# A change to a kernel

A Trainium2 kernel in raw Bass. Each change is traced through the code before it is run; then its result is given, and at the end why.

## The inputs

From the reference program:

~~~python
D_MODEL = 1024
BATCH = 1
SEQ = 256
DEPTH = 1
GRID_W = 64
CTX_LEN = 256
BLK = 128
WINDOW = 128
ROPE_BASE = 10000.0
EPS = 1e-6
NEG = -1e30
A_HEADS = 8
A_KV = 2
A_DH = 64
B_GROUPS = 4
B_DG = 64
B_CHUNK = 128
C_HEADS = 4
C_DQ = 32
C_DV = 64
D_MIX = A_HEADS * A_DH + B_GROUPS * B_DG + C_HEADS * C_DV
OFF_AQ = 0
OFF_AK = OFF_AQ + A_HEADS * A_DH
OFF_AV = OFF_AK + A_KV * A_DH
OFF_BU = OFF_AV + A_KV * A_DH
OFF_BV = OFF_BU + B_GROUPS * B_DG
OFF_CQ = OFF_BV + B_GROUPS * B_DG
OFF_CK = OFF_CQ + C_HEADS * 2 * C_DQ
OFF_CV = OFF_CK + C_HEADS * 2 * C_DQ
D_IN = OFF_CV + C_HEADS * C_DV
MOE_GROUPS = 4
MOE_PER_GROUP = 4
N_EXPERTS = MOE_GROUPS * MOE_PER_GROUP
MOE_TOPK = 2
D_EXPERT = 512
DEPTH_2 = 2
HEAD_DIM = 64
ROPE_DIM = HEAD_DIM // 4
ROPE_THETA = 500000.0
Q_BLOCK = 128
NEG_INF = -1e30
RMS_EPS = 1e-6
NSA_HEADS = 4
NSA_CMP_LEN = 32
NSA_CMP_STRIDE = 16
NSA_CMP_HIDDEN = 128
NSA_SEL_LEN = 64
NSA_SEL_TOPK = 16
NSA_WINDOW = 512
NSA_FORCE_SCORE = 1e4
FOX_HEADS = 6
def setup_inputs(seed=0):
    out = dict(first_inputs(seed))
    for name, value in second_inputs(seed + 1).items():
        if name != "x":
            out[name + "_2"] = value
    return out
def setup_inputs(seed=0):
    import zlib
    import numpy as np
    out = dict(_drawn_inputs(seed))
    spreads = {}
    factors = {'b_ada': 6.269,
     'g_mix': 8.0,
     'sink': 8.0,
     'bs_tok': 8.0,
     'g_tok': 8.0,
     'lam_q1': 64.0,
     'lam_k1': 8.0,
     'lam_q2': 8.0,
     'lam_k2': 8.0,
     'g_sub': 64.0,
     'g_ffn': 8.0,
     'b_rg': 8.0,
     'b_re': 27.483,
     'g_final': 106.017,
     'norm_g_2': 10.852,
     'nsa_cmp_pe_2': 64.0,
     'ada_b_2': 5.283,
     'nsa_cmp_w1_2': 3.788,
     'nsa_cmp_w2_2': 3.224,
     'fox_f_bias_2': 3.517}
    for name, (base, spread) in spreads.items():
        noise = np.random.default_rng([zlib.crc32(name.encode()), seed]).standard_normal(out[name].shape)
        drawn = base * np.exp(spread * noise) if base else spread * noise
        out[name] = jnp.asarray(drawn.astype(out[name].dtype))
    for name, factor in factors.items():
        out[name] = (out[name] * factor).astype(out[name].dtype)
    return out
~~~

## The kernel

This version passes the check below. Parts that the changes do not touch are left out, as marked.

~~~python
from contextlib import ExitStack
import numpy as np
import concourse.bass as bass
from concourse import mybir
F32 = mybir.dt.float32
F32R = mybir.dt.float32r
BF16 = mybir.dt.bfloat16
ACT = mybir.ActivationFunctionType
ALU = mybir.AluOpType
AX = mybir.AxisListType
P = 128
S = 256
NT = S // P
D = 1024
DC = D // P
UNIT = 2048
RING = 3
# ... lines 18 to 32 left out
FFN_GROUPS = FF // GW
NSA_H, DIL_H, FOX_H, HD = 4, 6, 6, 64
# ... lines 35 to 45 left out
T_SCALED = {0, 1, 2, 6, 7, 11, 12, 13}
NTB = len(T_COLS)
B1_UNITS = 12
MOE_UNITS = 3 * MOE_GROUPS
FFN_UNITS = 3 * FFN_GROUPS
MIX_UNITS = QKV // 256 + 2 + 3 * D // 256 + 3 + 4
LAYER_UNITS = 2 * FFN_UNITS + MIX_UNITS
LAYER0 = B1_UNITS + MOE_UNITS
# ... lines 54 to 60 left out
    at, n = {}, 0
    for name, width in fields:
        at[name] = slice(n, n + width)
# ... lines 64 to 70 left out
class Signal:
    def __init__(self, sem, per=1):
        self.sem, self.per = sem, per
        self.up = (sem, 1)
    def at(self, k=0, layer=0):
        return self.sem, layer * self.per + (k + 1)
def bass_network(nc, W, AD, x_in, ctx_in, s1_in, s2_in, k1_in, masks_in, gf_in, out):
    with ExitStack() as ctx:
# ... lines 79 to 82 left out
        def sig(name, per=1):
            return Signal(sem(name), per)
# ... lines 85 to 90 left out
        xn = sb("xn", [P, NT, D])
        hhi = sb("hhi", [P, DC, S], F32R)
        hlo = sb("hlo", [P, DC, S], F32R)
# ... lines 94 to 102 left out
        mod1 = sb("mod1", [P, 4 * B1_HALVES])
        modc = sb("modc", [P, 16])
        mod2 = sb("mod2", [P, 4 * B2_HALVES])
        modl = sb("modl", [P, 72])
        am = sb("am", [P, 8])
        am2 = sb("am2", [P, 8])
# ... lines 109 to 115 left out
        PS = ctx.enter_context(nc.psum_tensor("PS", [P, 8, 512], F32))
        ident, ones, tri = k1[:, K1["id"]], k1[:, K1["ones"]], k1[:, K1["tri"]]
        def z(a, n):
            return Z[:, a:a + n]
        ntmp = z(0, 1024).rearrange("p (b n) -> p b n", b=2)
# ... lines 121 to 148 left out
        hi_ready, lo_ready, unit_used = sem("hi_ready"), sem("lo_ready"), sem("unit_used")
# ... lines 150 to 159 left out
        def load(sp, c, e=0, first=False):
# ... lines 161 to 163 left out
            src = W[c] if isinstance(e, int) and e == 0 else W[bass.ds(u, 1)].rearrange("o p n -> p (o n)")
            sp.dma_start(raw[:, c % RING], src).then_inc(landed[c % RING], 16)
        def conv_hi(act, c, e=0):
            s = c % RING
            act.wait_ge(landed[s], e * 16 + 16 * (c // RING + 1))
            if not (isinstance(e, int) and c + 3 * e < RING):
                act.wait_ge(unit_used, e * 3 + (c - RING + 1))
            nc.scalar.activation(whi[:, s], raw[:, s], ACT.Copy).then_inc(hi_ready, 1)
        def conv_lo(dve, c, e=0):
            s = c % RING
            dve.wait_ge(hi_ready, e * 3 + (c + 1))
            nc.vector.tensor_tensor(wlo[:, s], raw[:, s], whi[:, s].bitcast(F32), ALU.subtract).then_inc(lo_ready, 1)
# ... lines 176 to 178 left out
        def load_half(sp, v, e=0):
            for i in range(2):
# ... lines 181 to 184 left out
                src = AD[2 * v + i] if isinstance(e, int) else AD[bass.ds(e * 4 + (2 * v + i), 1)].rearrange(
                    "o p n -> p (o n)")
                sp.dma_start(ada[:, i], src).then_inc(ada_landed[i], 16)
# ... lines 188 to 205 left out
        def half_sum(pe, v, bank, e=0):
# ... lines 207 to 214 left out
        def half_out(dve, v, bank, e=0):
            dve.wait_ge(ada_sum.sem, e * 2 + (v - PE_HALVES + 1))
            b0 = S1["bada"].start
            if isinstance(e, int):
                dst = mod1[:, 4 * v:4 * v + 4] if v < B1_HALVES else mod2[:, 4 * (v - B1_HALVES):4 * (v - B1_HALVES) + 4]
                bias = s1[:, b0 + 4 * v:b0 + 4 * v + 4]
            else:
                dst = mod2[:, bass.ds(e * 8 + 4 * (v - B1_HALVES), 4)]
                bias = s1[:, bass.ds(e * 8 + (b0 + 4 * v), 4)]
            nc.vector.tensor_tensor(dst, PS[:, bank, 0:4], bias, ALU.add).then_inc(*ada_out.up)
# ... lines 225 to 228 left out
        def project(u, xh, xl, bank, tiles=range(NT), lo_at=None):
            wh, wl = (w.rearrange("p (k n) -> p k n", k=DC) for w in u)
            for t in tiles:
                for k in range(DC):
                    if lo_at and t == 0 and k % 2 == 0:
                        nc.tensor.wait_ge(*lo_at[k // 2])
                    ins = mm3(PS[:, bank, t * 256:(t + 1) * 256], xh[:, k, t * P:(t + 1) * P], xl[:, k, t * P:(t + 1) * P],
                              wh[:, k], wl[:, k], k == 0, k == DC - 1)
            return ins
        def rows_product(u, kk, xh, xl, bank, start, stop, check=False, tiles=range(NT)):
            wh, wl = (w.rearrange("p (k n) -> p k n", k=2)[:, kk] for w in u)
            for t in tiles:
                for half in range(2):
                    ins = mm3(PS[:, bank + 2 * t + half], xh[:, t * P:(t + 1) * P], xl[:, t * P:(t + 1) * P],
# ... lines 243 to 255 stand in the diff
                    act.wait_ge(*x_at[t])
                nc.scalar.activation(dst[:, t], src[:, t], ACT.Square, scale=D ** -0.5,
                                     accum_out=st[:, t:t + 1]).then_inc(*N.ss.up)
                if t == 0:
                    act.wait_ge(*N.rstd.at(2 * k, l))
                    nc.scalar.activation(dst[:, 0], src[:, 0], ACT.Copy, scale=st[:, 4:5]).then_inc(*N.xa.up)
        def norm_pool(pool, N, k, l):
            for t in range(NT):
                pool.wait_ge(*N.ss.at(2 * k + t, l))
                nc.gpsimd.tensor_tensor(st[:, 2 + t:3 + t], st[:, t:t + 1], k1[:, K1["eps"]][:, 0:1], ALU.add)
                pool.drain()
                nc.gpsimd.tensor_tensor(st[:, 4 + t:5 + t], st[:, 2 + t:3 + t], k1[:, K1["half"]][:, 0:1],
                                        ALU.pow).then_inc(*N.rstd.up)
        def norm_dve(dve, N, k, l, src, dst):
            dve.wait_ge(*N.rstd.at(2 * k + 1, l))
            nc.vector.tensor_scalar(dst[:, 1], src[:, 1], st[:, 5:6], None, ALU.mult).then_inc(*N.xd.up)
        def turn(pe, done, src, bank, n):
            for c in range(n):
                for t in range(NT):
                    o = (c % 2) * 256 + t * P
                    ins = nc.tensor.transpose(PS[:, bank + c // 2, o:o + P], src[:, t, c * P:(c + 1) * P], ident)
# ... lines 277 to 285 stand in the diff
                act.wait_ge(*N.turned.at(4 * k + b, l))
                for c in range(2):
# ... lines 288 to 304 stand in the diff
        def split_act(act, turned, hi_sig, base, n, l):
            for b in range(n):
                act.wait_ge(*turned.at(base + b, l))
                nc.scalar.activation(hhi[:, 2 * b:2 * b + 2].rearrange("p c n -> p (c n)"), PS[:, b],
                                     ACT.Copy).then_inc(*hi_sig.up)
        def split_dve(dve, hi_sig, lo_sig, base, n, l):
            for b in range(n):
                dve.wait_ge(*hi_sig.at(base + b, l))
                nc.vector.tensor_tensor(hlo[:, 2 * b:2 * b + 2].rearrange("p c n -> p (c n)"), PS[:, b],
                                        hhi[:, 2 * b:2 * b + 2].bitcast(F32).rearrange("p c n -> p (c n)"),
                                        ALU.subtract).then_inc(*lo_sig.up)
        def gate_dve(dve, N, src, factor):
            nc.vector.tensor_scalar(gcol[:, :], src, factor, None, ALU.mult).then_inc(*N.gcol.up)
        def gate_pool(pool, N, k, l):
            pool.wait_ge(*N.gcol.at(k, l))
            nc.gpsimd.tensor_tensor(diag, mid(ident, [P, DC, P]), bc(gcol[:, :], [P, DC, P]), ALU.mult).then_inc(*N.diag.up)
        def gate_pe(pe, N, k, l, bank):
            pe.wait_ge(*N.diag.at(k, l))
            for c in range(DC):
                o = (c % 4) * P
                ins = nc.tensor.matmul(PS[:, bank + c // 4, o:o + P], ones, diag[:, c], start=True, stop=True)
            ins.then_inc(*N.row_mm.up)
        def gate_act(act, N, k, l, bank):
            act.wait_ge(*N.row_mm.at(k, l))
            nc.scalar.activation(row[:, :], PS[:, bank:bank + 2].rearrange("p b n -> p (b n)"), ACT.Copy).then_inc(*N.row.up)
        def residual(dve, done, y_at):
            for t in range(NT):
# ... lines 332 to 335 left out
                nc.vector.tensor_tensor(xs[:, t], xs[:, t], ytmp[:, t], ALU.add).then_inc(*done.up)
        def at_gate(c0, g):
            return c0 + (3 * g - 1 if g else 0)
        def pe_gate_up(pe, g, c0, E0, h0, e=0, lo_at=None):
# ... lines 340 to 349 left out
        def pe_down(pe, g, c, E0, h0, e=0):
# ... lines 351 to 369 left out
        def act_silu(act, g, c0, E0, h0, moe, e=0):
            p = 2 * (g % 2)
            act.wait_ge(unit_used, (E0 + e * 2) * 3 + (at_gate(c0, g) + 2))
# ... lines 373 to 375 left out
        def act_hi(act, g, c_down, E0, h0, e=0):
# ... lines 377 to 393 left out
        def hidden_pe(pe, n, c0, E0, h0, moe, row_at, lo_at=None):
# ... lines 395 to 401 left out
            def body(g, e):
                if moe:
                    pe.wait_ge(ada_out.sem, e * 2 + (EARLY_HALVES - PE_HALVES - 2 + g))
                pe_gate_up(pe, g, c0, E0, h0, e)
# ... lines 406 to 408 left out
                pe_down(pe, g - 1, at_gate(c0, g) + 2, E0, h0, e)
            hidden_loop(pe, n, body)
            last_down(pe, n - 1, c0 + 3 * n - 1, E0, h0)
            if moe:
                half_sum(pe, N_HALVES - 1, 0)
        def hidden_act(act, n, c0, E0, h0, moe):
            def body(g, e):
                c = at_gate(c0, g)
                conv_hi(act, c + RING, E0 + e * 2)
                act_silu(act, g, c0, E0, h0, moe, e)
                conv_hi(act, c + 1 + RING, E0 + e * 2)
                act_hi(act, g, c - 1, E0, h0, e)
                conv_hi(act, c + 2 + RING, E0 + e * 2)
            conv_hi(act, c0 + RING, E0)
            if moe:
                gates_act(act)
            act_silu(act, 0, c0, E0, h0, moe)
# ... lines 426 to 432 stand in the diff
                conv_lo(dve, c + RING, E0 + e * 2)
                if moe:
                    half_steps(dve, v, 0, e)
                dve_h(dve, g, h0, moe, e)
                conv_lo(dve, c + 1 + RING, E0 + e * 2)
# ... lines 438 to 441 left out
                conv_lo(dve, c + 2 + RING, E0 + e * 2)
            conv_lo(dve, c0 + RING, E0)
            dve_h(dve, 0, h0, moe)
            conv_lo(dve, c0 + 1 + RING, E0)
            dve_lo(dve, 0, h0)
# ... lines 447 to 453 stand in the diff
            sig(f"b1_{n}") for n in ("scores", "negmax", "exp", "p_turned", "pt_out", "pv", "o_out"))
        sink_sum, sink_exp, lam_sum, lam_exp, gelu_done, var_done, vn_scale, vn_done, gm_mm, yb_done, yc_var, yc_scale = (
            sig(n) for n in ("sink_sum", "sink_exp", "lam_sum", "lam_exp", "gelu_done", "var_done", "vn_scale", "vn_done",
                             "gm_mm", "yb_done", "yc_var", "yc_scale"))
        y1_turned, y1_hi, y1_lo, y1_half = sig("y1_turned"), sig("y1_hi"), sig("y1_lo"), sig("y1_half")
        def out_product(pe, c, e, half_done):
            for w in range(4):
                u = unit(pe, c + w, e)
                for tiles in ((0, 1),) if w < 3 else ((0,), (1,)):
                    for kk in range(2):
                        ins = rows_product(u, kk, hhi[:, 2 * w + kk], hlo[:, 2 * w + kk], 4, w + kk == 0, w + kk == 4, False, tiles)
# ... lines 465 to 467 left out
        router_hi, router_lo, logits, route_d, route_a, gates_done, gt_mm, gt_out, gb_mm, gb_out = (
            sig(n) for n in ("router_hi", "router_lo", "logits", "route_d", "route_a", "gates_done", "gt_mm", "gt_out",
                             "gb_mm", "gb_out"))
        cond_done = sig("cond_done")
        xc_tok = z(0, 2048).rearrange("p (t n) -> p t n", t=2)
        crow = z(2048, 2048)
        xcn = z(4096, 2048).rearrange("p (t n) -> p t n", t=2)
        zhi, zlo = zr[:, 0], zr[:, 1]
# ... lines 476 to 481 left out
        for u_, (_, c_) in enumerate(IN_UNITS):
# ... lines 483 to 543 left out
        def route_dve(dve):
# ... lines 545 to 589 left out
            nc.vector.tensor_tensor(a[5], a[5], a[8], ALU.add)
# ... lines 591 to 594 left out
        def route_act(act):
            for i, (src, dst) in enumerate(((96, 104), (188, 190))):
                n = 8 if i == 0 else 2
                act.wait_ge(*route_d.at(i))
                nc.scalar.activation(sm[:, dst:dst + n], sm[:, src:src + n], ACT.Exp).then_inc(*route_a.up)
        s_code = k1[:, K1["code"]][:, 0:4]
        def pe_block1(pe):
            pe.wait_ge(small_in, 32)
            pe.wait_ge(*cond_done.at(0))
            for v in range(PE_HALVES):
                if v >= 2:
                    pe.wait_ge(*ada_rows_out.at(v - 2))
                for i in range(2):
                    pe.wait_ge(ada_landed[i], 16 * (v + 1))
                    for k in range(4):
                        n = 4 * i + k
                        ins = nc.tensor.matmul(PS[0:2, 6 + v % 2, :], cs[:, n:16:8], ada[:, i, 512 * k:512 * k + 512],
                                               start=n == 0, stop=n == 7)
                    ins.then_inc(ada_used_pe, 1)
            norm_pe(pe, N1, 0, 0, xn, 0)
            pe.wait_ge(*ada_rows_out.at(PE_HALVES - 1))
            for c in range(16):
                ins = nc.tensor.transpose(PS[:, 6, 2 * c:2 * c + 2], crow[0:2, c * P:(c + 1) * P], ident[0:2, 0:2])
            ins.then_inc(*ada_cols.up)
            pe.wait_ge(*mod_ready.at(0))
            norm_pe(pe, N1, 1, 0, xcn, 4)
            pe.wait_ge(*N1.lo.at(7))
            for u in range(8):
                both = unit(pe, u)
                for src in ("c", "x"):
                    if (u, src) not in FILL:
                        continue
                    f = FILL[u, src]
                    if f >= 6:
                        pe.wait_ge(*proj_out.at(f - 6))
                    xh, xl = (hhi, hlo) if src == "x" else (zhi, zlo)
                    project(both, xh, xl, f % 6).then_inc(unit_used if src == "x" else proj_mm.sem, 1)
# ... lines 632 to 635 left out
            for i, (src, _, _) in enumerate(TURNS):
# ... lines 637 to 642 left out
                for t in range(NT):
                    ins = nc.tensor.transpose(PS[:, i % 4, t * P:(t + 1) * P], src[:, t], ident)
# ... lines 645 to 655 left out
            for i in range(PASSES + 2):
                if i < PASSES:
                    q, k, _ = a_scores(i)
# ... lines 659 to 663 left out
                if 1 <= i <= PASSES:
# ... lines 665 to 668 left out
                    for c in range(4):
                        ins = nc.tensor.transpose(PS[:, 2 + p % 2, c * P:(c + 1) * P], pr[:, p % 2, c * P:(c + 1) * P], ident)
# ... lines 671 to 686 left out
            turn(pe, y1_turned, xn, 0, DC)
            gate_pe(pe, N1, 0, 0, 4)
            pe.wait_ge(*N1.row.at(0))
            pe.wait_ge(*ada_out.at(EARLY_HALVES - 2 - PE_HALVES))
            pe.wait_ge(*y1_lo.at(3))
            out_product(pe, 8, 0, y1_half)
            norm_pe(pe, N1, 2, 0, xn, 4)
            gate_pe(pe, N1, 1, 0, 2)
            pe.wait_ge(*N1.lo.at(11))
            pe.wait_ge(*router_lo.at(0))
            for t in range(NT):
                for k in range(DC):
                    ts = slice(t * P, (t + 1) * P)
                    ins = mm3(PS[:, 6, 32 * t:32 * t + 20], hhi[:, k, ts], hlo[:, k, ts], rh[:, k], rl[:, k], k == 0, k == DC - 1)
            ins.then_inc(*logits.up)
            hidden_pe(pe, MOE_GROUPS, B1_UNITS, 0, 0, True, N1.row.at(1))
        def act_block1(act):
# ... lines 704 to 708 left out
            act.wait_ge(x_landed, 32)
            norm_act(act, N1, 0, 0, xs, xn)
            norm_act_ctx(act)
            for v in range(PE_HALVES):
                act.wait_ge(ada_used_pe, 2 * v + 2)
                nc.scalar.activation(crow[0:2, 512 * v:512 * v + 512], PS[0:2, 6 + v % 2, :], ACT.Copy).then_inc(*ada_rows_out.up)
            spread_act(act, N1, 0, 0, hhi, mod1[:, 0:8], 0, am)
            spread_act(act, N1, 1, 0, zhi, modc[:, 0:8], 4, am2)
            for u in range(RING):
                conv_hi(act, u)
            for u in range(8):
                for src in ("c", "x"):
                    if (u, src) in FILL:
                        if src == "c":
# ... lines 723 to 727 left out
                        nc.scalar.activation(dst, PS[:, FILL[u, src] % 6].rearrange("p (t n) -> p t n", t=2),
                                             ACT.Copy).then_inc(*proj_out.up)
                conv_hi(act, u + RING)
# ... lines 731 to 733 left out
            for i, (_, dst, scale) in enumerate(TURNS):
                act.wait_ge(*t1_mm.at(i))
                nc.scalar.activation(dst, PS[:, i % 4, 0:256], ACT.Copy, scale=scale).then_inc(*t1_out.up)
            act.wait_ge(*lam_sum.at(0))
            nc.scalar.activation(lexp, lsum, ACT.Exp).then_inc(*lam_exp.up)
            for i in range(PASSES + 1):
                if i < PASSES:
# ... lines 741 to 743 left out
                    bias = nms[:, i:i + 1] if i < 16 else nm1[:, i:i + 1]
                    nc.scalar.activation(pr[:, i % 2], PS[:, i % 2], ACT.Exp, bias=bias,
# ... lines 746 to 752 left out
                if i in (8, 16):
                    t = i // 8 - 1
                    act.wait_ge(*sink_sum.at(t))
# ... lines 756 to 768 stand in the diff
        def norm_stats(act, x_at):
            for t in range(NT):
                act.wait_ge(*x_at[t])
                nc.scalar.activation(xn[:, t], xs[:, t], ACT.Square, scale=D ** -0.5,
                                     accum_out=st[:, t:t + 1]).then_inc(*N3.ss.up)
        def pool_block1(pool):
            nc.gpsimd.memset(zb[:, :], 0.0)
            pool.wait_ge(small_in, 32)
            nc.gpsimd.tensor_copy(idb[:, :], ident).then_inc(*const_made.up)
            norm_pool(pool, N1, 0, 0)
            pool.wait_ge(*N1.xa.at(0))
            pool.wait_ge(*N1.xd.at(0))
            norm_pool(pool, N1, 1, 0)
# ... lines 782 to 819 left out
            norm_pool(pool, N3, 0, 0)
        def dve_block1(dve):
# ... lines 822 to 831 left out
            nc.vector.tensor_reduce(lsum, lt, AX.X, ALU.add).then_inc(*lam_sum.up)
            norm_dve(dve, N1, 0, 0, xs, xn)
            norm_dve(dve, N1, 1, 0, xc_tok, xcn)
            dve.wait_ge(*ada_cols.at(0))
            cols = PS[:, 6, 0:32].rearrange("p (c s) -> p s c", s=2)
            b0 = S1["bada"].start
            nc.vector.tensor_tensor(mod1[:, 0:16], cols[:, 0], s1[:, b0:b0 + 16], ALU.add)
            nc.vector.tensor_tensor(modc[:, :], cols[:, 1], s1[:, b0:b0 + 16], ALU.add).then_inc(*mod_ready.up)
            dve.drain()
            factors_dve(dve, N1, mod1[:, 8:16], s1[:, S1["gmix"]], am)
            factors_dve(dve, N1, modc[:, 8:16], s1[:, S1["gmix"]], am2)
            spread_dve(dve, N1, 0, 0, hhi, hlo, mod1[:, 0:8], 0, am)
            spread_dve(dve, N1, 1, 0, zhi, zlo, modc[:, 0:8], 4, am2)
            for u in range(RING):
                conv_lo(dve, u)
            for u in range(8):
                conv_lo(dve, u + RING)
                if u >= 3:
                    half_out(dve, u + 1, 6 + (u + 1) % 2)
# ... lines 851 to 855 left out
            for t in range(NT):
                v4 = pj[:, t, OFF_BV:OFF_CQ].rearrange("p (g n) -> p g n", g=4)
                nc.vector.tensor_reduce(vstat[:, 16 + 4 * t:20 + 4 * t], v4, AX.X, ALU.add)
# ... lines 859 to 861 left out
            sq = xn[:, :, 0:256]
            for t in range(NT):
                v4 = pj[:, t, OFF_BV:OFF_CQ].rearrange("p (g n) -> p g n", g=4)
                nc.vector.tensor_tensor(v4, v4, bc(vstat[:, 16 + 4 * t:20 + 4 * t], [P, 4, 64]), ALU.add)
# ... lines 866 to 868 left out
            for t in range(NT):
                nc.vector.tensor_reduce(vstat[:, 4 * t:4 * t + 4], sq[:, t].rearrange("p (g n) -> p g n", g=4), AX.X, ALU.add)
            dve.drain()
            nc.vector.tensor_scalar(vstat[:, 0:8], vstat[:, 0:8], 1.0 / B_D, EPS, ALU.mult, ALU.add).then_inc(*var_done.up)
# ... lines 873 to 892 left out
            def finish(f):
# ... lines 894 to 922 left out
                nc.vector.tensor_scalar(vstat[:, 0:4], vstat[:, 0:4], 1.0 / C_V, EPS, ALU.mult, ALU.add).then_inc(*yc_var.up)
# ... lines 924 to 928 left out
            for i in range(PASSES + 3):
# ... lines 930 to 936 left out
                if i in (7, 15):
                    dve.drain()
                    t = i // 8
                    nc.vector.tensor_tensor(stmp[:, 8 * t:8 * t + 8], s1[:, S1["sink"]], nms[:, 8 * t:8 * t + 8],
                                            ALU.add).then_inc(*sink_sum.up)
# ... lines 942 to 947 left out
                    half_steps(dve, v, 0)
                    half_steps(dve, v, 1)
# ... lines 950 to 956 stand in the diff
            gate_dve(dve, N1, mod1[:, 40:48], 1.0)
# ... lines 958 to 963 stand in the diff
            conv_lo(dve, B1_UNITS + 3 * MOE_GROUPS - 1 + RING, 0)
            final_norm(dve, 0, xs, N2.x_new)
        def final_norm(dve, k, dst, done):
            dve.wait_ge(gf_landed, 16 * (k + 1))
            for t in range(NT):
                dve.wait_ge(*N3.rstd.at(2 * k + t))
                nc.vector.scalar_tensor_tensor(dst[:, t], xs[:, t], st[:, 4 + t:5 + t], gfin, ALU.mult,
                                               ALU.mult).then_inc(*done.up)
        N2 = Norm("n2", 3)
# ... lines 973 to 978 left out
        B = {n: sig(n, per) for n, per in names.items()}
        PASSES2 = 20
        FILL_BANK = (4, 5, 6, 4, 5)
# ... lines 982 to 1000 left out
        G += [xn[:, :, 768:1024], oc_part.rearrange("p (t n) -> p t n", t=2)]
        ATT_GATES = {3 * (h // 2) + h % 2: (5 + h // 2, h % 2) for h in range(14)}
        FF0, QK0 = LAYER0, LAYER0 + FFN_UNITS
# ... lines 1004 to 1006 left out
        WO0, FF1 = BR0 + 3, QK0 + MIX_UNITS
# ... lines 1008 to 1016 left out
                return tb[r, T_DQ + h // 2], tb[r, T_DK + h // 2], 1 + h // 2, C_DV + 64 * h
            return tb[r, T_FQ + h // 2], tb[r, T_FK + h // 2], 0, C_FV + 64 * h
        def y_slot(first, n):
            return xn[:, :, first:first + 64 * n].rearrange("p t (h n) -> p h t n", h=n)
        def pe_norm2(pe, k, l):
            norm_pe(pe, N2, k, l, xn, 4)
            gate_pe(pe, N2, k, l, 2)
        def lo_at(k, l):
            return [N2.lo.at(4 * k + b, l) for b in range(4)]
        def pe_layer(pe, l):
            E0 = l * (LAYER_UNITS // RING)
            pe_norm2(pe, 0, l)
            hidden_pe(pe, FFN_GROUPS, FF0, E0, l * (2 * FFN_GROUPS) + MOE_GROUPS, False, N2.row.at(0, l), lo_at(0, l))
            pe_norm2(pe, 1, l)
            for j in range(3):
                if j == 2:
                    pe.wait_ge(*N2.row.at(1, l))
                project(unit(pe, QK0 + j, E0), hhi, hlo, j, lo_at=None if j else lo_at(1, l)).then_inc(unit_used, 1)
            with pe.Fori(0, 3) as i:
                for j in range(3):
                    pe.wait_ge(B["q_out"].sem, l * 12 + i * 3 + (j + 1))
                    project(unit(pe, QK0 + 3 + j, E0 + i), hhi, hlo, j).then_inc(unit_used, 1)
            def gate_unit(f, bank, tile=None):
                ins = project(unit(pe, CG[f], E0), hhi, hlo, bank, range(NT) if tile is None else (tile,))
# ... lines 1041 to 1044 left out
            for i, b in enumerate(ORDER2):
# ... lines 1046 to 1074 left out
            nc.tensor.transpose(PS[:, 2, 0:P], hidt, ident).then_inc(*B["hid_turned"].up)
# ... lines 1076 to 1102 left out
            for i in range(PASSES2 + 2):
                if i < PASSES2:
                    q, k, mk, _ = pass2(i)
# ... lines 1106 to 1124 left out
                if i >= 2:
# ... lines 1126 to 1131 left out
                    bank, slot, v = FILL_BANK[p // 4], (p % 4) * 2, pass2(p)[3]
# ... lines 1133 to 1144 left out
            turn(pe, B["y2_turned"], xn, 0, 6)
            pe.wait_ge(*B["y2_lo"].at(2, l))
            u = unit(pe, BR0, E0)
            for kk in range(2):
                ins = rows_product(u, kk, hhi[:, kk], hlo[:, kk], 4, kk == 0, kk == 1)
            ins.then_inc(unit_used, 1)
            u = unit(pe, BR0 + 1, E0)
            rows_product(u, 0, hhi[:, 2], hlo[:, 2], 0, True, True).then_inc(*B["dil_mm"].up)
            pe.wait_ge(*B["br_out"].at(0, l))
            rows_product(u, 1, hhi[:, 3], hlo[:, 3], 4, True, False).then_inc(unit_used, 1)
            u = unit(pe, BR0 + 2, E0)
            for kk in range(2):
                ins = rows_product(u, kk, hhi[:, 4 + kk], hlo[:, 4 + kk], 4, False, kk == 1)
            ins.then_inc(unit_used, 1)
            pe.wait_ge(*B["br_out"].at(2, l))
            turn(pe, B["y2_turned"], mg, 0, DC)
            pe.wait_ge(*B["y2_lo"].at(6, l))
# ... lines 1162 to 1176 stand in the diff
                    nc.scalar.activation(qj[:, :, bass.ds(i * 768 + j * 256, 256)], PS[:, j].rearrange("p (t n) -> p t n", t=2),
                                         ACT.Copy).then_inc(*B["q_out"].up)
                    conv_hi(act, QK0 + j + RING, E0 + i)
            def gate_out(f, bank, conv=True):
                act.wait_ge(unit_used, E0 * 3 + (CG[f] + 1))
                nc.scalar.activation(G[f], PS[:, bank].rearrange("p (t n) -> p t n", t=2), ACT.Copy).then_inc(*B["m_out"].up)
                if conv:
                    conv_hi(act, CG[f] + RING, E0)
            act.wait_ge(*B["fox_abs"].at(0, l))
            nc.scalar.activation(ge.rearrange("p (t n) -> p t n", t=2), qj[:, :, C_G:C_F], ACT.Exp, scale=-1.0)
            nc.scalar.activation(fe, fe, ACT.Exp, scale=-1.0)
            act.drain()
            nc.scalar.activation(fe, fe, ACT.Ln, bias=1.0).then_inc(*B["fox_ln"].up)
            def turned_out(a, b):
                for i in range(a, b, 2):
                    act.wait_ge(*B["tb_mm"].at(i, l))
                    k = ORDER2[i]
                    nc.scalar.activation(tb[:, k], PS[:, i % 4, 0:256], ACT.Copy,
                                         scale=HD ** -0.5 if k in T_SCALED else 1.0).then_inc(*B["tb_act"].up)
            conv_hi(act, CG[0] + RING, E0)
            turned_out(0, 6)
            conv_hi(act, CG[1] + RING, E0)
# ... lines 1199 to 1215 left out
            for i in range(PASSES2 + 1):
                if i < PASSES2:
# ... lines 1218 to 1220 left out
                    for t in range(NT):
                        n = 2 * i + t
                        o = slice(256 * t, 256 * t + P * (t + 1))
                        ins = nc.scalar.activation(pr2[:, i % 2, o], PS[:, i % 2, o], ACT.Exp, bias=nm2[:, n:n + 1],
# ... lines 1225 to 1235 left out
                if done[1]:
                    conv_hi(act, CG[done[0]] + RING, E0)
# ... lines 1238 to 1242 left out
                    ins = nc.scalar.activation(G[f], G[f], ACT.Sigmoid)
                ins.then_inc(*B["sig_done"].up)
            split_act(act, B["y2_turned"], B["y2_hi"], 0, 3, l)
# ... lines 1246 to 1255 stand in the diff
                    gate_pool(pool, N2, k, l)
                norm_pool(pool, N2, k, l)
                if k == 0:
                    gate_pool(pool, N2, k, l)
                if k == 1:
                    nc.gpsimd.memset(cb, 0.0)
                    nc.gpsimd.memset(fl, 0.0)
                    nc.gpsimd.memset(ct, 0.0)
                    nc.gpsimd.memset(hidt, 0.0)
                    nc.gpsimd.memset(fr, 1.0).then_inc(*B["zeroed"].up)
        def dve_norm2(dve, k, l):
            norm_dve(dve, N2, k, l, xs, xn)
            spread_dve(dve, N2, k, l, hhi, hlo, modl[:, 24 * k:24 * k + 8], 4, am)
        def dve_prepare(dve, k, l):
            factors_dve(dve, N2, modl[:, 24 * k + 8:24 * k + 16], s2[:, S2["ng"]][:, 8 * k:8 * k + 8], am)
            gate_dve(dve, N2, modl[:, 24 * k + 16:24 * k + 24], 1.0 if k == 1 else 0.5)
        def dve_layer(dve, l):
            E0 = l * (LAYER_UNITS // RING)
            dve.drain()
            nc.vector.tensor_copy(modl[:, :], mod2[:, bass.ds(l * 72, 72)])
            nc.vector.tensor_copy(s2[:, :].unsqueeze(1), s2_all[:, bass.ds(l, 1)])
            dve.drain()
            dve_prepare(dve, 0, l)
            dve_norm2(dve, 0, l)
# ... lines 1280 to 1287 stand in the diff
            dve.wait_ge(*B["q_out"].at(11, l))
            x = qj[:, :, 0:N_ROT * HD].rearrange("p t (h r) -> p t h r", r=HD)
            c, s_ = (k1[:, K1[n]].rearrange("p (t n) -> p t n", t=2).unsqueeze(2).to_broadcast([P, 2, N_ROT, 8])
# ... lines 1291 to 1293 left out
            nc.vector.tensor_tensor(fz2, qj[:, :, C_F:C_F + 6], mid(s2[:, S2["fb"]], [P, 2, 6]), ALU.add)
# ... lines 1295 to 1301 left out
            nc.vector.tensor_scalar(ge, ge, 1.0, None, ALU.add)
            dve.drain()
            nc.vector.reciprocal(ge, ge)
            nc.vector.tensor_copy(fl[0:6], bc(ident[0:6, 0:6], [6, 6, 256]))
            conv_lo(dve, CG[0] + RING, E0)
# ... lines 1307 to 1426 left out
            for g in range(3):
                bank, o = (6, 256 * g) if g < 2 else (4, 0)
# ... lines 1429 to 1437 left out
            nc.vector.tensor_tensor(dp[0], dp[0], dp[1], ALU.add)
            dve.drain()
            nc.vector.tensor_tensor(y_slot(256, 2), dp[0].rearrange("p (h t n) -> p h t n", h=2, t=2),
                                    dp[2].rearrange("p (h t n) -> p h t n", h=2, t=2), ALU.add).then_inc(*B["y2_made"].up)
            split_dve(dve, B["y2_hi"], B["y2_lo"], 0, 3, l)
            def branch(b, bank, dst):
                dve.wait_ge(*B["sig_done"].at(b, l))
                for j in range(4):
                    cols = slice(256 * (j % 2), 256 * (j % 2) + 256)
                    ins = nc.vector.tensor_tensor(dst[:, :, 256 * j:256 * j + 256], PS[:, bank + j // 2:bank + 4:2, cols],
                                                  G[4 * b + j], ALU.mult)
                if b:
                    dve.drain()
                    ins = nc.vector.tensor_tensor(mg, mg, dst, ALU.add)
# ... lines 1452 to 1454 left out
            conv_lo(dve, BR0 + RING, E0)
            dve.wait_ge(*B["dil_mm"].at(0, l))
            branch(1, 0, mt2[0])
            conv_lo(dve, BR0 + 1 + RING, E0)
            dve.wait_ge(unit_used, E0 * 3 + (BR0 + 3))
# ... lines 1460 to 1470 stand in the diff
        block = ctx.enter_context(nc.Block())
        @block.sync
        def _(sp):
# ... lines 1474 to 1503 left out
            for t in range(NT):
                sp.wait_ge(*N3.x_new.at(t))
# ... lines 1506 to 1508 left out
        def _(pe):
# ... lines 1510 to 1513 left out
        def _(act):
# ... lines 1515 to 1519 left out
        def _(dve):
# ... lines 1521 to 1526 left out
        def _(pool):
# ... lines 1528 to 1593 left out
    gate, up, down = [], [], []
# ... lines 1595 to 1656 left out
~~~

## The check

Each version is built for the chip and then run in the instruction-level simulator with its race detector on. The run must end, and the outputs must be finite and agree with the reference within bounds. A version can fail by a data race, a semaphore race, a deadlock, NaN or inf, wrong values, a read of memory that it has not written, or a refusal by the build. The simulator fills memory that was never written with NaN and refuses most reads of bytes that still belong to an earlier tile. The race detector takes semaphore waits and drains, with what follows from them, as order. Queue order serves between TensorE's matmuls and transposes, except in the row-tile case below; on another engine it does not order a compute instruction's write after an earlier compute instruction's read, whatever the distance. It also counts as data races, when nothing orders them, two engines on one PSUM bank and 32-partition quadrant, reads included; two matmuls from different row tiles of one tiling mode into one bank and quadrant; and two Pool instructions in which different Q7 cores both read or both write the same 16 partitions, the cores being counted from each operand's start partition. A wait on an engine's compute instruction covers its earlier compute instructions. Most reads of SBUF or PSUM bytes last written under another tensor's name are refused, padding included.

## Change 1, to the kernel above

~~~diff
--- before.py
+++ after.py
@@ -243,13 +243,15 @@
                               wh[:, half * 512:(half + 1) * 512], wl[:, half * 512:(half + 1) * 512], start, stop, check)
             return ins
         class Norm:
-            def __init__(self, name, per):
+            def __init__(self, name, per, stats_only=False):
                 self.ss, self.rstd = (sig(f"{name}_{n}", 2 * per) for n in ("squares", "rstd"))
-                self.xa, self.xd, self.am = (sig(f"{name}_{n}", per) for n in ("scaled0", "scaled1", "factors"))
+                self.x_new = sig(f"{name}_x_new", 2 * per)
+                if stats_only:
+                    return
+                self.xa, self.xd, self.am, self.full = (sig(f"{name}_{n}", per) for n in ("scaled0", "scaled1", "factors", "full"))
                 self.turned, self.hi, self.lo = (sig(f"{name}_{n}", 4 * per) for n in ("turned", "hi", "lo"))
                 self.gcol, self.diag, self.row_mm, self.row = (sig(f"{name}_{n}", per) for n in
                                                                ("gate", "diag", "row_mm", "row"))
-                self.x_new = sig(f"{name}_x_new", 2 * per)
         def norm_act(act, N, k, l, src, dst, x_at=(None, None)):
             for t in range(NT):
                 if x_at[t]:
@@ -277,9 +279,13 @@
                 if c % 2:
                     ins.then_inc(*done.up)
         def norm_pe(pe, N, k, l, src, bank):
-            pe.wait_ge(*N.xa.at(k, l))
-            pe.wait_ge(*N.xd.at(k, l))
-            turn(pe, N.turned, src, bank, DC)
+            for t, scaled in enumerate((N.xa, N.xd)):
+                pe.wait_ge(*scaled.at(k, l))
+                for c in range(DC):
+                    o = (c % 2) * 256 + t * P
+                    ins = nc.tensor.transpose(PS[:, bank + c // 2, o:o + P], src[:, t, c * P:(c + 1) * P], ident)
+                    if t and c % 2:
+                        ins.then_inc(*N.turned.up)
         def spread_act(act, N, k, l, hi, shift, bank, am_):
             act.wait_ge(*N.am.at(k, l))
             for b in range(4):
@@ -288,17 +294,25 @@
                     ins = nc.scalar.activation(hi[:, 2 * b + c], PS[:, bank + b, c * 256:(c + 1) * 256], ACT.Identity,
                                                scale=am_[:, 2 * b + c:2 * b + c + 1], bias=shift[:, 2 * b + c:2 * b + c + 1])
                 ins.then_inc(*N.hi.up)
+            act.wait_ge(*N.lo.at(4 * k + 1, l))
+            for c in range(2):
+                ins = nc.scalar.activation(ntmp[:, 1, c * 256:(c + 1) * 256], PS[:, bank + 3, c * 256:(c + 1) * 256],
+                                           ACT.Identity, scale=am_[:, 6 + c:7 + c], bias=shift[:, 6 + c:7 + c])
+            ins.then_inc(*N.full.up)
         def factors_dve(dve, N, scale, g, am_):
             nc.vector.scalar_tensor_tensor(am_[:, :], scale, 1.0, g, ALU.add, ALU.mult).then_inc(*N.am.up)
         def spread_dve(dve, N, k, l, hi, lo, shift, bank, am_):
-            dve.wait_ge(*N.am.at(k, l))
+            dve.drain()
             for b in range(4):
                 dve.wait_ge(*N.hi.at(4 * k + b, l))
-                for c in range(2):
-                    nc.vector.tensor_scalar(ntmp[:, b % 2, c * 256:(c + 1) * 256], PS[:, bank + b, c * 256:(c + 1) * 256],
-                                            am_[:, 2 * b + c:2 * b + c + 1], shift[:, 2 * b + c:2 * b + c + 1],
-                                            ALU.mult, ALU.add)
-                dve.drain()
+                if b < 3:
+                    for c in range(2):
+                        nc.vector.tensor_scalar(ntmp[:, b % 2, c * 256:(c + 1) * 256], PS[:, bank + b, c * 256:(c + 1) * 256],
+                                                am_[:, 2 * b + c:2 * b + c + 1], shift[:, 2 * b + c:2 * b + c + 1],
+                                                ALU.mult, ALU.add)
+                    dve.drain()
+                else:
+                    dve.wait_ge(*N.full.at(k, l))
                 nc.vector.tensor_tensor(lo[:, 2 * b:2 * b + 2].rearrange("p c n -> p (c n)"), ntmp[:, b % 2],
                                         hi[:, 2 * b:2 * b + 2].bitcast(F32).rearrange("p c n -> p (c n)"),
                                         ALU.subtract).then_inc(*N.lo.up)
@@ -426,7 +440,6 @@
             conv_hi(act, c0 + 1 + RING, E0)
             act_hi(act, 0, None, E0, h0)
             hidden_loop(act, n, body)
-            conv_hi(act, c0 + 3 * n - 1 + RING, E0)
         def hidden_dve(dve, n, c0, E0, h0, moe):
             def body(g, e):
                 c, v = at_gate(c0, g), EARLY_HALVES - 1 + g
@@ -447,7 +460,7 @@
             hidden_loop(dve, n, body)
             if moe:
                 half_out(dve, N_HALVES - 1, 0)
-        N1, N3 = Norm("n1", 3), Norm("n3", 2)
+        N1, N3 = Norm("n1", 3), Norm("n3", 2, stats_only=True)
         proj_mm, proj_out, rope_a, rope_c, t1_mm, t1_out = (
             sig(n) for n in ("proj_mm", "proj_out", "rope_a", "rope_c", "t1_mm", "t1_out"))
         s_mm, negmax, exp_done, p_turned, pt_out, pv_done, o_out = (
@@ -756,13 +769,15 @@
                     nc.scalar.activation(stmp[:, 8 * t:8 * t + 8], stmp[:, 8 * t:8 * t + 8], ACT.Exp).then_inc(*sink_exp.up)
             split_act(act, y1_turned, y1_hi, 0, 4, 0)
             gate_act(act, N1, 0, 0, 4)
-            for u in range(8, 12):
+            for u in range(8, 11):
                 conv_hi(act, u + RING)
             norm_act(act, N1, 2, 0, xs, xn, [N1.x_new.at(t) for t in range(NT)])
+            conv_hi(act, 11 + RING)
             spread_act(act, N1, 2, 0, hhi, mod1[:, 24:32], 4, am)
             gate_act(act, N1, 1, 0, 2)
             route_act(act)
             hidden_act(act, MOE_GROUPS, B1_UNITS, 0, 0, True)
+            conv_hi(act, LAYER0 - 1 + RING)
             norm_stats(act, [N1.x_new.at(2 + t) for t in range(NT)])
         def norm_act_ctx(act):
             norm_act(act, N1, 1, 0, xc_tok, xcn)
@@ -950,7 +965,7 @@
             dve.drain()
             gate_dve(dve, N1, mod1[:, 16:24], 1.0)
             split_dve(dve, y1_hi, y1_lo, 0, 4, 0)
-            for u in range(8, 12):
+            for u in range(8, 11):
                 conv_lo(dve, u + RING)
             factors_dve(dve, N1, mod1[:, 32:40], s1[:, S1["gffn"]], am)
             dve.wait_ge(*N1.row.at(0))
@@ -958,6 +973,7 @@
             residual(dve, N1.x_new, (y1_half.at(0), (unit_used, B1_UNITS)))
             norm_dve(dve, N1, 2, 0, xs, xn)
             spread_dve(dve, N1, 2, 0, hhi, hlo, mod1[:, 24:32], 4, am)
+            conv_lo(dve, 11 + RING)
             route_dve(dve)
             hidden_dve(dve, MOE_GROUPS, B1_UNITS, 0, 0, True)
             residual(dve, N1.x_new, ((y_sum, 1), (y_sum, 2)))
@@ -1162,15 +1178,17 @@
             out_product(pe, WO0, E0, B["y_half"])
             pe_norm2(pe, 2, l)
             hidden_pe(pe, FFN_GROUPS, FF1, E0, l * (2 * FFN_GROUPS) + MOE_GROUPS + FFN_GROUPS, False, N2.row.at(2, l), lo_at(2, l))
-        def act_norm2(act, k, l):
+        def act_norm2(act, k, l, c=None, e=0):
             norm_act(act, N2, k, l, xs, xn, [N2.x_new.at(2 * k + t, l) for t in range(NT)])
+            if c is not None:
+                conv_hi(act, c + RING, e)
             spread_act(act, N2, k, l, hhi, modl[:, 24 * k:24 * k + 8], 4, am)
             gate_act(act, N2, k, l, 2)
         def act_layer(act, l):
             E0 = l * (LAYER_UNITS // RING)
             act_norm2(act, 0, l)
             hidden_act(act, FFN_GROUPS, FF0, E0, l * (2 * FFN_GROUPS) + MOE_GROUPS, False)
-            act_norm2(act, 1, l)
+            act_norm2(act, 1, l, FF0 + FFN_UNITS - 1, E0)
             with act.Fori(0, 4) as i:
                 for j in range(3):
                     act.wait_ge(unit_used, (E0 + i) * 3 + (QK0 + j + 1))
@@ -1246,10 +1264,11 @@
             for u in range(3):
                 conv_hi(act, BR0 + u + RING, E0)
             split_act(act, B["y2_turned"], B["y2_hi"], 3, 4, l)
-            for u in range(4):
+            for u in range(3):
                 conv_hi(act, WO0 + u + RING, E0)
-            act_norm2(act, 2, l)
+            act_norm2(act, 2, l, WO0 + 3, E0)
             hidden_act(act, FFN_GROUPS, FF1, E0, l * (2 * FFN_GROUPS) + MOE_GROUPS + FFN_GROUPS, False)
+            conv_hi(act, FF1 + FFN_UNITS - 1 + RING, E0)
         def pool_layer(pool, l):
             for k in range(3):
                 if k:
@@ -1280,8 +1299,8 @@
             hidden_dve(dve, FFN_GROUPS, FF0, E0, l * (2 * FFN_GROUPS) + MOE_GROUPS, False)
             dve_prepare(dve, 1, l)
             residual(dve, N2.x_new, [(y_sum, l * 4 + 3 + t) for t in range(NT)])
+            dve_norm2(dve, 1, l)
             conv_lo(dve, FF0 + FFN_UNITS - 1 + RING, E0)
-            dve_norm2(dve, 1, l)
             with dve.Fori(0, 4) as i:
                 for j in range(3):
                     conv_lo(dve, QK0 + j + RING, E0 + i)
@@ -1460,11 +1479,12 @@
             branch(2, 4, mt2[1])
             conv_lo(dve, BR0 + 2 + RING, E0)
             split_dve(dve, B["y2_hi"], B["y2_lo"], 3, 4, l)
-            for u in range(4):
+            for u in range(3):
                 conv_lo(dve, WO0 + u + RING, E0)
             dve_prepare(dve, 2, l)
             residual(dve, N2.x_new, (B["y_half"].at(0, l), (unit_used, E0 * 3 + (WO0 + 4))))
             dve_norm2(dve, 2, l)
+            conv_lo(dve, WO0 + 3 + RING, E0)
             hidden_dve(dve, FFN_GROUPS, FF1, E0, l * (2 * FFN_GROUPS) + MOE_GROUPS + FFN_GROUPS, False)
             residual(dve, N2.x_new, [(y_sum, l * 4 + 5 + t) for t in range(NT)])
             conv_lo(dve, FF1 + FFN_UNITS - 1 + RING, E0)
~~~

### Trace

1. Inventory, in diff order.
- `Norm`: adds `full` (per `per`), moves `x_new`, and lets N3 keep only `ss`, `rstd`, `x_new`.
- `norm_pe`: 8 transposes of tile 0 after `xa`, then 8 of tile 1 after `xd`. Four banks from `bank`; `turned` rises on tile 1, odd c.
- `spread_act`: after `lo.at(4k+1)`, two activations from `PS[bank+3]` into `ntmp[:, 1]`, then `full`.
- `spread_dve`: drain replaces the `am` wait; b = 3 waits for `full` instead of computing.
- `hidden_act`: its final `conv_hi` goes to the callers.
- N3 becomes `stats_only=True`.
- `act_block1` and `dve_block1`: the conversion of unit 14 moves later; `conv_hi(LAYER0 - 1 + RING)` is added.
- `act_norm2` takes c, e; the FF0, WO0 and FF1 tail conversions move, with the matching `conv_lo` moves for FF0 and WO0.

2. `Norm`. Which N3 names are used? `norm_stats` uses `ss`, `norm_pool` uses `ss` and `rstd`, `final_norm` uses `rstd` and a `done` argument, and sync waits `N3.x_new`. All four printed uses lie within the three signals kept. `full.at(k, l)` with `per` 3 and one increment per spread gives l*3 + k + 1, which matches three spreads per layer.

3. `norm_pe`, increments. Tile 1, c = 1, 3, 5, 7 makes four increments of `turned`. A bank b holds c = 2b and 2b+1, with o = 0, 256 for t = 0 and 128, 384 for t = 1. When `turned` fires for bank b at t = 1, c = 2b+1, all four pieces of the bank are issued earlier on PE, and matmuls complete in program order. Values are unaffected.

4. `norm_pe`, the waits. Before, both `xa` and `xd` preceded the first transpose; now only `xa` precedes tile 0's transposes, which write all four banks: c = 0..7 gives `bank + c // 2` = bank .. bank+3. The removed early `xd` wait covered everything DVE did before `norm_dve`. Does anything that DVE still reads sit in those banks?

5. Take `norm_pe(pe, N1, 2, 0, xn, 4)`, banks 4 to 7. Just before it, `out_product(pe, 8, 0, y1_half)` calls `rows_product(..., 4, ..., tiles)`, which writes `PS[:, bank + 2 * t + half]`: t = 0 in banks 4, 5 and t = 1 in banks 6, 7. These are consumed by `residual(dve, N1.x_new, (y1_half.at(0), (unit_used, B1_UNITS)))`, one loop trip per t, ending in `.then_inc(*done.up)`. The body between is left out, but its y_at pair shows tile 0 released by `y1_half` and tile 1 by `unit_used` 12; the product exists nowhere but in banks 4 to 7.

6. What does `xa.at(2)` prove? In `norm_act`, with t = 0: wait `x_new.at(0)` (value 1), Square of tile 0, then, still inside the t = 0 trip, wait `rstd.at(4)` and Copy with `then_inc(*N.xa.up)`. The wait on `x_new.at(1)` and the Square of tile 1 come in the next trip. `norm_pool` at t = 0 waits `ss.at(4)` only and increments `rstd`. Thus the chain to `xa` is: DVE tile 0's add, ACT Square 0, Pool rstd 0, ACT Copy 0. Nothing in it follows DVE's tile 1.

7. DVE after its `x_new` value 1 goes on to tile 1: it waits `unit_used` 12 and reads banks 6, 7. PE after `xa` issues tile 0's transposes c = 4..7 into banks 6, 7. Could another line order PE after that read? PE between `out_product` and these transposes has only the `xa` wait. `xd`, raised by `norm_dve` after the whole residual, comes afterwards. ACT's moved conversions do not help: `conv_hi(act, 11 + RING)` now follows `norm_act`, and it waits `unit_used`, a PE signal, in any case. Order among PE's own writes is in place, but the DVE read against the PE write of banks 6 and 7, over all partitions, is unordered. By the Trainium skill's PSUM page, TensorE writing a bank and quadrant that VectorE reads must be kept apart by a semaphore; a transpose could also overwrite y before it is added.

8. Is the same hole elsewhere? `pe_norm2(pe, 2, l)` follows `out_product(pe, WO0, E0, ...)` with banks 4 to 7 and a per-tile residual: the same shape. `pe_norm2(pe, 1, l)` follows `hidden_pe`, with per-tile `y_sum`; its y banks are in left-out lines. For N1 k = 0 and k = 1 no such residual precedes.

9. `spread_act`'s new write. Who else holds `ntmp[:, 1]`? DVE wrote and read it at b = 1; that read finished with the subtraction that raises `lo` to 4k+2, exactly `lo.at(4k+1)`. DVE's b = 2 uses `ntmp[:, 0]`. At b = 3 DVE waits `full`, then subtracts. At the next spread DVE's b = 1 write is after its own `full` wait. `xc_tok` also overlays Z 0..2048: ACT's reads precede its `hi`, which DVE awaited before `lo`; DVE's reads precede the new drain. Closed.

10. PSUM in the same place: ACT reads bank+3 twice while DVE is at most in bank+2, and DVE no longer reads bank+3. PE reuse after `lo.at(4k+3)` covers `full`, because that subtraction waited for it.

11. The removed `am` wait: `factors_dve` ran on DVE itself, and `dve.drain()` now orders it. ACT's late read of `am_[:, 6 + c]` ends before `full`, hence before the next `factors_dve`. No fault.

12. Conversions: `c0 + 3n - 1` = 12 + 96 - 1 = 107 = `LAYER0 - 1`, with MOE_UNITS 96. Unit 14 is hi-converted before 15, and 14 is the third unit of group 0, needed after gate and up. DVE's spread waits for `hi` that follows `conv_hi(14)`, whose `unit_used` 12 comes from `out_product` alone. `FF0 + FFN_UNITS - 1 + RING` = QK0 + 2 is first used at j = 2, and WO0 + 3 + RING = FF1 + 2 likewise third. No cycle appears.

13. Weighing: the one kind of fault found is the early tile-0 transposes into banks 6 and 7, in block 1 and in step 8's same shape, against `residual`'s tile-1 read. The missing order holds whatever the timing, so a detector based on waits should report it, before any effect on values is compared. The residual's hidden body is the only uncertainty. The forecast is a data race.

Verdict before the run: it fails with a data race (chance of passing: 9 in 100).

### Result

The version failed with a data race.

~~~text
PsumBankConflict: PSUM bank conflict (core 0): PE WRITE(PS) and the earlier DVE READ(PS) both use PSUM bank 6, partitions 0-31, and nothing orders them: the earlier instruction is DVE instruction #263 and engine PE is only synchronized with DVE instructions through #262.
Prior Instruction I-6875 : DVE TensorTensor wait:S[unit_used]>=12 out=[dt.float32@Z_set+9728:[[10752, 128], [1, 1024]]] in=[dt.float32@PS_set+3072:[[4096, 128], [1, 1024]], dt.float32@row_set:[[1024, 128], [1, 1024]]] op=AluOpType.mult 
Current Instruction I-1637 :  PE Matmult out=[dt.float32@PS_set+3072:[[4096, 128], [1, 128]]] in=[dt.float32@k1_set:[[698, 128], [1, 128]], dt.float32@xn_set+512:[[2048, 128], [1, 128]]] start_tensor_calc=True stop_tensor_calc=True is_transpose=True tile_size=(128, 128) tile_position=(0, 0) 
~~~

## Trying a fix

Steps 4 to 7 found this fault: PE's `Matmult` I-1637 is a tile 0 transpose into bank 6, and DVE's `TensorTensor` I-6875, instruction #263 behind `unit_used` 12, is tile 1's residual read at `PS_set+3072`. PE is ordered only through #262. Banks 6 and 7 need `xd` before c = 4.

~~~diff
--- before.py
+++ after.py
@@ -280,7 +280,9 @@
                     ins.then_inc(*done.up)
         def norm_pe(pe, N, k, l, src, bank):
-            for t, scaled in enumerate((N.xa, N.xd)):
-                pe.wait_ge(*scaled.at(k, l))
+            pe.wait_ge(*N.xa.at(k, l))
+            for t in range(NT):
                 for c in range(DC):
+                    if t == 0 and c == DC // 2:
+                        pe.wait_ge(*N.xd.at(k, l))
                     o = (c % 2) * 256 + t * P
                     ins = nc.tensor.transpose(PS[:, bank + c // 2, o:o + P], src[:, t, c * P:(c + 1) * P], ident)
~~~

Tile 0's c = 0 to 3 touch only banks 4 and 5, whose residual read precedes `x_new` and so `xa`. Everything in banks 6 and 7, and all of tile 1, now follows `xd`, which `norm_dve` raises after the residual. The shared helper covers every N1 and N2 use, and signal counts stay the same. `norm_dve` needs nothing from these transposes, so no cycle arises. The risk is a later fault hidden until now, in the left-out lines or the `ntmp` handover. Chance of passing: 85 in 100.

The patched version passed the check.

The run confirms that order before banks 6 and 7 is enough for the check; the patched version was not run on a chip. It cures the fault, and gives up the overlap of tile 0's c = 4 to 7 with tile 1's residual and scaling. "Tile 0's c = 0 to 3 touch only banks 4 and 5" fails for `norm_pe(pe, N1, 0, 0, xn, 0)`: banks 0 and 1. There, and before N1's k = 1, no residual needs the wait.

## Why change 1 failed

The rule is the check's, and the skill's PSUM page gives it too: two engines on one bank and quadrant need order. In the kernel before the change, `pe.wait_ge(*N.xd.at(k, l))` stood ahead of every transpose in `norm_pe`, and where a residual comes first, `xd` rises after the whole of it. A chip could be harmed, if the two accesses met, by `PSUM_COLLISION`, or by y overwritten before it is added.

The trace in hindsight. The forecast was right, and steps 5 to 7 decided it; the message settles the doubt about which banks the residual's hidden body reads for tile 1. Step 12 is false where it says "14 is the third unit of group 0". `at_gate(12, 1)` is 12 + 3 - 1 = 14, so 14 is group 1's gate unit, 15 its up unit, and group 0's down unit is 14 + 2 = 16. Step 8's same hole before `pe_norm2(pe, 2, l)` was not run alone; the patched version closes it in the shared `norm_pe`. Its remark on `pe_norm2(pe, 1, l)` rested on left-out lines; the same wait stands there.

To carry over. When one early wait is split into per-tile waits, list for each PSUM bank the first tile's writes touch which other engines last read or wrote it, and check that the remaining waits follow those accesses, including those that belong to the other tile.
